# A change to a kernel

A Trainium2 kernel in Tile. Each change is traced through the code before it is run; then its result is given, and at the end why.

## The inputs

From the reference program:

~~~python
D_MODEL = 1024
BATCH = 1
SEQ = 1024
DEPTH = 1
DEC_BATCH = 8
DEC_SEQ = 4
PAST_LEN = 8192
PAGE_SIZE = 128
D_MIX = D_MODEL
D_SSD = D_MIX // 2
SSD_HEAD_DIM = 64
SSD_HEADS = D_SSD // SSD_HEAD_DIM
SSD_GROUPS = 2
SSD_STATE = 128
SSD_CONV_W = 4
SSD_CHUNK = 128
SSD_CONV_DIM = D_SSD + 2 * SSD_GROUPS * SSD_STATE
D_S5 = D_MIX - D_SSD
S5_CH = 16
S5_GROUPS = D_S5 // S5_CH
S5_STATE = 64
S5_DT_MIN = 0.001
S5_DT_MAX = 0.1
SSD_DT_MIN = 0.001
SSD_DT_MAX = 0.1
D_FF = -(-8 * D_MODEL // (3 * 256)) * 256
IN_PROJ = D_SSD + SSD_CONV_DIM + SSD_HEADS + D_S5
N_ADA = 6
EPS = 1e-6
kernel_name = "hymba_ssd_s5_adaln_decode_step"
~~~

The reference program's inputs, by name, type and shape:

~~~text
x_prompt: float32 [1, 1024, 1024]
x_sample: float32 [8, 4, 1024]
c_prompt: float32 [1, 1024]
c_sample: float32 [8, 1024]
state_ssd: float32 [1, 8, 8, 64, 128]
state_conv: float32 [1, 8, 3, 1024]
state_s5_re: float32 [1, 8, 32, 64]
state_s5_im: float32 [1, 8, 32, 64]
w_ada: float32 [1, 1024, 6144]
b_ada: float32 [1, 6144]
norm1_g: float32 [1, 1024]
w_in: float32 [1, 1024, 2056]
conv_w: float32 [1, 4, 1024]
conv_b: float32 [1, 1024]
ssd_dt_bias: float32 [1, 8]
ssd_A_log: float32 [1, 8]
ssd_D: float32 [1, 8]
ssd_norm_g: float32 [1, 512]
s5_A_re: float32 [1, 32, 64]
s5_A_im: float32 [1, 32, 64]
s5_log_step: float32 [1, 32]
s5_B_re: float32 [1, 32, 64, 16]
s5_B_im: float32 [1, 32, 64, 16]
s5_C_re: float32 [1, 32, 16, 64]
s5_C_im: float32 [1, 32, 16, 64]
s5_D: float32 [1, 512]
w_glu: float32 [1, 512, 512]
b_glu: float32 [1, 512]
w_out: float32 [1, 1024, 1024]
norm2_g: float32 [1, 1024]
w_ffn_gate: float32 [1, 1024, 2816]
w_ffn_up: float32 [1, 1024, 2816]
w_ffn_down: float32 [1, 2816, 1024]
w_ada_f: float32 [1024, 2048]
b_ada_f: float32 [2048]
normf_g: float32 [1024]
~~~

## The kernel

This version passes the check below. Parts that the changes do not touch are left out, as marked.

~~~python
import numpy as np
import concourse.bass as bass
from concourse import mybir
F32 = mybir.dt.float32
F32R = mybir.dt.float32r
I32 = mybir.dt.int32
AF = mybir.ActivationFunctionType
ALU = mybir.AluOpType
PSUM = bass.MemoryType.PSUM
DRAM = bass.MemoryType.DRAM
BL = ((0, 384), (384, 384), (768, 288))
NF = 22
GROUPS = (4, 4, 4, 4, 3, 3)
CST = {}
_o = 0
for _n, _w in (("ident", 128), ("mle", 128), ("sel", 9), ("smq", 2), ("msle", 32), ("msgt", 32),
               ("mgt", 128), ("dmask", 16), ("same", 8), ("scmask", 64)):
    CST[_n] = (_o, _w)
    _o += _w
    if _n == "msgt":
        CST1 = _o
CSTW = _o
PAR = {}
_o = 0
for _n, _w in (("b_ada", 64), ("gs", 64), ("conv_w", 32), ("conv_b", 8), ("D", 4), ("norm_g", 4), ("b_glu", 4),
               ("s5_D", 4), ("dt_bias", 8), ("A_log", 8), ("cT", 72),
               ("h0re", 128), ("h0im", 128), ("cs", 192)):
    PAR[_n] = (_o, _w)
    _o += _w
    if _n == "A_log":
        PAR1 = _o
PARW = _o
EXP_C = [1.0 / 5040, 1.0 / 720, 1.0 / 120, 1.0 / 24, 1.0 / 6, 0.5, 1.0]
MAGIC = 12582912.0
MAN = {mybir.EngineType.PE}
MAN0 = {mybir.EngineType.PE, mybir.EngineType.DVE, mybir.EngineType.Activation, mybir.EngineType.Pool}
def build(tc, nc, A, O):
    V, S, G, T, SY = nc.vector, nc.scalar, nc.gpsimd, nc.tensor, nc.sync
    mult, add, sub = ALU.mult, ALU.add, ALU.subtract
    uid = [0]
    def nm(p):
        uid[0] += 1
        return f"{p}_{uid[0]}"
    stack = []
    def pool(name, side="left", **k):
        p = tc.tile_pool(name=name, bufs=k.pop("bufs", 1), side=side, **k)
        h = p.__enter__()
        stack.append((name, p))
        return h
    def close(name):
        for i in range(len(stack) - 1, -1, -1):
            if stack[i][0] == name:
                stack.pop(i)[1].__exit__(None, None, None)
                return
    cp = pool("const")
    st = pool("stream")
    ub = pool("ub")
    s5c = pool("s5c", side="right")
    pap = pool("psa", space=PSUM)
    phase = {}
    def psum_phase(n, mm, ps):
        if phase:
            close("ps" + phase["n"])
        phase.update(n=n, mm=mm, ps=ps, pool=pool("ps" + n, space=PSUM))
# ... lines 65 to 67 left out
    def store(o, i):
        return S.dma_start(o, i)
    def dma(o, i):
        if anchor[0] is None:
            return SY.dma_start(o, i)
        with tc.issue_after(anchor[0].ins):
            return SY.dma_start(o, i)
    def tl(p, shape, tag, dt=F32, bufs=1):
        return p.tile(shape, dt, tag=tag, name=nm(tag), bufs=bufs)
    def ps(shape=(128, 512)):
        return phase["pool"].tile(list(shape), F32, tag="ps", name=nm("ps"), bufs=phase["ps"])
    def psm():
        return phase["pool"].tile([128, 512], F32, tag="mm", name=nm("mm"), bufs=phase["mm"])
    def tt(e, o, a, b, op):
        e.tensor_tensor(o, a, b, op)
    def ts(o, a, s1, s2=None, o0=mult, o1=add, e=None):
        if s2 is None:
            (e or V).tensor_scalar(o, a, s1, None, o0)
        else:
            (e or V).tensor_scalar(o, a, s1, s2, o0, o1)
    def stt(o, a, s, b, o0, o1):
        V.scalar_tensor_tensor(o, a, s, b, o0, o1)
    def act(o, a, f, bias=0.0, scale=1.0):
        S.activation(o, a, f, bias=bias, scale=scale)
    def mm(o, l, r, start=True, stop=True):
        T.matmul(o, l, r, start=start, stop=stop)
    cst = tl(cp, [128, CST1], "cst")
# ... lines 95 to 97 left out
    C = {n: cst[:, o:o + w] if o < CST1 else cst2[:, o - CST1:o - CST1 + w] for n, (o, w) in CST.items()}
    P = {n: par[:, o:o + w] if o < PAR1 else par2[:, o - PAR1:o - PAR1 + w] for n, (o, w) in PAR.items()}
    ones = tl(cp, [128, 128], "ones")
# ... lines 101 to 104 left out
    mod = tl(cp, [128, 64, 9], "mod")
    def raw_tile():
        return tl(st, [128, 2048], "raw", bufs=2)
    def split_w(raw, lo_eng):
        out = []
        for h in range(2):
            hi = tl(st, [128, 1024], "wh", F32R, bufs=2)
            lo = tl(st, [128, 1024], "wl", F32R, bufs=2)
            r = raw[:, 1024 * h:1024 * h + 1024]
            act(hi, r, AF.Copy)
            tt(lo_eng[h] if type(lo_eng) is tuple else lo_eng, lo, r, hi.bitcast(F32), sub)
            out.append((hi, lo))
        return out
    def pair(src, lo_eng=G):
        raw = raw_tile()
        dma(raw, src)
        return split_w(raw, lo_eng)
    def group(o, wk, rk):
        n = len(wk)
        for s in range(3):
            for k in range(n):
                w = wk[k][1 if s == 2 else 0]
                r = rk[k][1 if s == 1 else 0]
                mm(o, w, r, start=(s == 0 and k == 0), stop=(s == 2 and k == n - 1))
    def ada_load(m0, n, p, tag, bufs):
        raw = tl(p, [128, 1024 * n], tag, bufs=bufs).rearrange("p (k c) -> p k c", k=8)
        ld = dma(raw, A["w_ada"][m0 // 2].rearrange("p (k c) -> p k c", c=256)[:, :, 128 * (m0 % 2):128 * (m0 % 2 + n)])
        return raw, ld
    def ada_mm(raw, n, pt="pa"):
        pa = pap.tile([128, 512], F32, tag=pt, name=nm("pa"), bufs=1)
        for kk in range(2):
            for j in range(4):
                mm(pa[32 * j:32 * j + 32, 0:128 * n], cs[:, 2 * j + kk, :], raw[:, 2 * j + kk, :],
                   start=(kk == 0), stop=(kk == 1))
        sb = tl(cp, [128, 256], "adasb", bufs=2)
        act(sb[:, 0:128 * n], pa[:, 0:128 * n], AF.Copy)
        return pa, sb
    def ada_fin(m0, n, pa, sb):
        for h in range(n):
            mm(pa[:, 256 + 16 * h:265 + 16 * h], sb[:, 128 * h:128 * h + 128], C["sel"])
        o = pa[:, 256:256 + 16 * n].rearrange("p (h r) -> p h r", r=16)[:, :, 0:9]
        d = mod[:, m0:m0 + n, :]
        sh = [128, n, 9]
        if n == 1:
            ts(d, o, c1[:, m0:m0 + 1], P["gs"][:, m0:m0 + 1], add, mult)
        else:
            tt(V, d, o, c1[:, m0:m0 + n].unsqueeze(2).to_broadcast(sh), add)
            tt(V, d, d, P["gs"][:, m0:m0 + n].unsqueeze(2).to_broadcast(sh), mult)
    def ada(m0, n, p, tag, bufs, pt="pa"):
        raw, ld = ada_load(m0, n, p, tag, bufs)
        ada_fin(m0, n, *ada_mm(raw, n, pt))
        return ld
    ada_next = [16]
    def ada_more(n):
        for _ in range(n):
            if ada_next[0] < 64:
                ada(ada_next[0], 1, st, "arw", 1)
                ada_next[0] += 1
    ada_raw = [None]
    ada_open = [None]
    def ada_a():
        m = ada_next[0]
        if ada_raw[0] is not None:
            ada_open[0] = (m, 1) + ada_mm(ada_raw[0], 1)
            m = ada_next[0] = m + 1
        ada_raw[0] = ada_load(m, 1, st, "arw", 1)[0] if m < 64 else None
    def ada_b():
        ada_fin(*ada_open[0])
    def rsqrt(o, ssq, n, scale):
        ms = tl(cp, [128, 9], "rq_m", bufs=2)[:, 0:n]
        t = tl(cp, [128, 9], "rq_t", bufs=2)[:, 0:n]
        it = tl(cp, [128, 9], "rq_i", I32, bufs=2)[:, 0:n]
        ts(ms, ssq, scale, 1e-6, mult, add)
        V.tensor_scalar(it, ms.bitcast(I32), 1, None, ALU.logical_shift_right)
        V.tensor_scalar(it, it, -1, 0x5F3759DF, mult, add)
        y = it.bitcast(F32)
        for r in range(3):
            stt(t, y, -0.5, y, mult, mult)
            tt(V, t, t, ms, mult)
            stt(o if r == 2 else y, t, 1.5, y, add, mult)
    def nbt(pt="nb"):
        return pap.tile([128, 512], F32, tag=pt, name=nm("nb"), bufs=1)
    def rstd_bcast(accs, w, pt):
        p1 = nbt(pt)
        n = -(-w // 128)
        for c in range(n):
            for i, acc in enumerate(accs):
                mm(p1[:, 384 + 2 * c:385 + 2 * c], acc[:, 128 * c:128 * c + 128], ones[:, 0:1],
                   start=(i == 0), stop=(i == len(accs) - 1))
        rs = tl(cp, [128, 3], "rs", bufs=2)[:, 0:n]
        rsqrt(rs, p1[:, 384:384 + 2 * n].rearrange("p (c z) -> p c z", z=2)[:, :, 0], n, 1.0 / 1024)
        for c in range(n):
            mm(p1[:, 128 * c:128 * c + 128], rs[:, c:c + 1].to_broadcast([128, 128]), ident)
        return p1
    def norm_mod(b, k, d, x, rstd, ia, ib, w):
        wp = w if b < 2 else 256
        stt(d[:, 0:wp], x[:, 0:wp], mod[:, ia + k, 0:1], rstd[:, 0:wp], mult, mult)
        if b == 2:
            a = mod[:, ia + k, 1:9].unsqueeze(2).to_broadcast([128, 8, 4])
            bb = mod[:, ib + k, 1:9].unsqueeze(2).to_broadcast([128, 8, 4])
            dv = d[:, 256:288].rearrange("p (b l) -> p b l", l=4)
            tt(V, d[:, 256:288], x[:, 256:288], rstd[:, 256:288], mult)
            tt(V, dv, dv, a, mult)
            tt(V, dv, dv, bb, add)
    def bias_hl(b, k, d, ib, hi, lo, w, full, e):
        wp = w if b < 2 else 256
        bs = mod[:, ib + k, 0:1]
        if full:
            act(d[:, 0:wp], d[:, 0:wp], AF.Identity, bias=bs)
            act(hi, d, AF.Copy)
            tt(e, lo, d, hi.bitcast(F32), sub)
        else:
            act(hi, d, AF.Identity, bias=bs)
            stt(lo, d, bs, hi.bitcast(F32), add, sub)
    def sq_acc(acc, src, w, first, e, p=None, bufs=2):
        if first:
            if w % 128:
                V.memset(acc[:, w:384], 0.0)
            act(acc[:, 0:w], src, AF.Square)
        else:
            sq = tl(p or cp, [128, 384], "sq", bufs=bufs)
            act(sq[:, 0:w], src, AF.Square)
            tt(e, acc[:, 0:w], acc[:, 0:w], sq[:, 0:w], add)
    def ub_tiles(b):
        w = BL[b][1]
        return (tl(ub, [128, 8, w], f"uh{b}", F32R), tl(ub, [128, 8, w], f"ul{b}", F32R))
    xp = pool("xp")
    wdt = tl(xp, [128, 8, 32], "wdt")
    xTv = A["xT"].rearrange("k p t -> p k t")
    XB = []
    AR = []
    def ada_ld(k):
        raw = tl(xp, [128, 2048], "araw", bufs=3).rearrange("p (k c) -> p k c", k=8)
        for h in range(2):
            m = k + 8 * h
            ld = dma(raw[:, :, 128 * h:128 * h + 128],
                     A["w_ada"][m // 2].rearrange("p (k c) -> p k c", c=256)[:, :, 128 * (m % 2):128 * (m % 2) + 128])
        AR.append(raw)
        return ld
    def x_ld(b):
        c0, w = BL[b]
        xb = tl(xp, [128, 8, w], f"xb{b}")
        for h in range(4):
            dma(xb[:, 2 * h:2 * h + 2, :], xTv[:, 2 * h:2 * h + 2, c0:c0 + w])
        XB.append(xb)
    x_ld(0)
    dma(par, A["par"][:, 0:PAR1])
# ... lines 252 to 266 left out
    def ada_do(k, fin):
        if fin:
            pa, sb = ast[k]
            for h in range(2):
                mm(pa[:, 256 + 16 * h:265 + 16 * h], sb[:, 128 * h:128 * h + 128], C["sel"])
            o = pa[:, 256:288].rearrange("p (h r) -> p h r", r=16)[:, :, 0:9]
            d, c, g = mod[:, k:k + 9:8, :], c1[:, k:k + 9:8], P["gs"][:, k:k + 9:8]
            sh = [128, 2, 9]
            tt(V, d, o, c.unsqueeze(2).to_broadcast(sh), add)
            tt(V, d, d, g.unsqueeze(2).to_broadcast(sh), mult)
        else:
            ast[k] = ada_mm(AR[k], 2)
    def prep_a(b, k):
        c0, w = BL[b]
        xk = XB[b][:, k, :]
        tt(G if b == 2 else V, xk, xk, RB[b], mult)
    def prep_m(b, k):
        xk = XB[b][:, k, :]
        wp = BL[b][1] if b < 2 else 256
        ak, bk = mod[:, 8 + k, :], mod[:, k, :]
        if b == 1:
            act(xk, xk, AF.Identity, bias=bk[:, 0:1], scale=ak[:, 0:1])
        else:
            ts(xk[:, 0:wp], xk[:, 0:wp], ak[:, 0:1], bk[:, 0:1])
        if b == 2:
            dv = xk[:, 256:288].rearrange("p (b l) -> p b l", l=4)
            for v, op in ((ak, mult), (bk, add)):
                tt(V, dv, dv, v[:, 1:9].unsqueeze(2).to_broadcast([128, 8, 4]), op)
    def prep_h(b, k):
        act(U[b][0][:, k, :], XB[b][:, k, :], AF.Copy)
    def prep_l(b, k):
        tt(V if b == 1 else G, U[b][1][:, k, :], XB[b][:, k, :], U[b][0][:, k, :].bitcast(F32), sub)
    og = {}
    def u_mm(b, k):
        w = BL[b][1]
        for hh, p in ((0, 0), (0, 2), (1, 0), (1, 2), (0, 1), (1, 1)):
            mm(og[hh, b][:, 0:w], W0[hh][1 if p == 2 else 0][:, 128 * k:128 * k + 128],
               U[b][1 if p == 1 else 0][:, k, :], start=(k == 0 and p == 0), stop=(k == 7 and p == 1))
    def dt_mm(b, k):
        for j in range(3):
            n = 32 if b == 2 and j == 2 else 128
            mm(pd[32 * j:32 * j + 32, 128 * b:128 * b + n], wdt[:, k, :], XB[b][:, k, 128 * j:128 * j + n],
               start=(k == 0 and b == 0), stop=(k == 7 and b == 2))
    sacc = {}
    def stat_sq(b, k0, k1):
        c0, w = BL[b]
        if k0 == 0:
            sacc[b] = [tl(xp, [128, 384], "acc", bufs=4) for e in range(2)]
        for k in range(k0, k1):
            e = (0, 1, 0, 1, 0, 1, 0, 0)[k]
            sq_acc(sacc[b][e], XB[b][:, k, :], w, k < 2, (V, G)[e], xp, 4)
        if k1 == 8:
            tt(V, sacc[b][0], sacc[b][0], sacc[b][1], add)
    def stat_mm(b):
        for c in range(3):
            mm(PQ[2][:, 384 + 6 * b + 2 * c:385 + 6 * b + 2 * c], sacc[b][0][:, 128 * c:128 * c + 128], ones[:, 0:1])
    def stat_r(b, n):
        rs = tl(cp, [128, 9], "rs", bufs=2)[:, 0:3 * n]
        rsqrt(rs, PQ[2][:, 384 + 6 * b:384 + 6 * b + 6 * n].rearrange("p (c z) -> p c z", z=2)[:, :, 0], 3 * n, 1.0 / 1024)
        return rs
    def stat_b(b, rs):
        w = BL[b][1]
        for c in range(3):
            mm(PQ[b][:, 128 * c:128 * c + 128], rs[:, c:c + 1].to_broadcast([128, 128]), ident)
        xk = XB[b][:, 0, :]
        tt(V, xk, xk, PQ[b][:, 0:w], mult)
        rb = tl(xp, [128, w], f"rb{b}")
        act(rb, PQ[b][:, 0:w], AF.Copy)
        RB.append(rb)
        og[1, b] = ps()
    RB = []
    U = [ub_tiles(b) for b in range(3)]
    dtraw = tl(cp, [128, 9, 8], "dtraw")
    with tc.manual_schedule(engines=MAN0):
        V.memset(cs, 0.0)
        act(cs, cs, AF.Silu)
        PQ = [ps() for b in range(3)]
        for b in range(3):
            og[0, b] = psm()
        pd = nbt()
        for b in range(2):
            stat_sq(b, 0, 8)
            stat_mm(b)
        tt(V, c1, P["b_ada"], C["scmask"], add)
        act(cs[:, :, 0:9], P["cT"].rearrange("p (k r) -> p k r", r=9), AF.Silu)
        rs = stat_r(0, 2)
        W0 = split_w(raw0, (V, G))
        ada_do(0, False)
        stat_b(0, rs[:, 0:3])
        ada_do(0, True)
        prep_m(0, 0)
        prep_h(0, 0)
        stat_b(1, rs[:, 3:6])
        prep_m(1, 0)
        prep_h(1, 0)
        prep_l(0, 0)
        prep_l(1, 0)
        prep_a(0, 1)
        prep_a(1, 1)
        u_mm(0, 0)
        stat_sq(2, 0, 2)
        ada_do(1, False)
        u_mm(1, 0)
        stat_sq(2, 2, 8)
        ada_do(1, True)
        dt_mm(0, 0)
        dt_mm(1, 0)
        prep_m(1, 1)
        prep_h(1, 1)
        prep_m(0, 1)
        ada_do(2, False)
        prep_h(0, 1)
        prep_l(1, 1)
        prep_l(0, 1)
        prep_a(0, 2)
        prep_a(1, 2)
        stat_mm(2)
        ada_do(2, True)
        rs = stat_r(2, 1)
        for k in range(1, 11):
            n, m = k + 1, k - 3
            if k < 8:
                u_mm(0, k)
            if n < 8:
                prep_m(1, n)
                prep_h(1, n)
                prep_m(0, n)
            if k < 6:
                ada_do(k + 2, False)
            if k < 8:
                u_mm(1, k)
            if k == 1:
                stat_b(2, rs)
            if 0 <= m + 1 < 8:
                prep_m(2, m + 1)
# ... lines 402 to 416 left out
            if k < 6:
                ada_do(k + 2, True)
            if m >= 0:
                u_mm(2, m)
                dt_mm(2, m)
    og = [og[hh, b] for hh in range(2) for b in range(3)]
    pt = nbt("pa")
    for b in range(3):
        nj = 3 if b < 2 else 2
        ds = tl(cp, [128, 384], "sq", bufs=2)[:, 0:128]
        V.memset(ds, 0.0)
        act(ds[0:32 * nj, :], pd[0:32 * nj, 128 * b:128 * b + 128], AF.Copy)
        if b == 2:
            V.tensor_copy(ds[64:96, :].rearrange("p (j t) -> p j t", j=4),
                          pd[64:96, 256:288].unsqueeze(1).to_broadcast([32, 4, 32]))
        T.transpose(pt[:, 128 * b:128 * b + 128], ds, ident)
    for b in range(3):
        V.tensor_copy(dtraw[:, 3 * b:3 * b + 3, :],
                      pt[:, 128 * b:128 * b + 96].rearrange("p (j r) -> p j r", r=32)[:, :, 0:8])
    close("xp")
    dt = tl(cp, [128, 9, 8], "dt")
    dA = tl(cp, [128, 9, 8], "dA")
    dec = tl(cp, [128, 9, 8], "dec")
    eAt = tl(cp, [128, 64], "eAt")
    eAs = tl(cp, [128, 64], "eAs")
    tmp = tl(st, [128, 1024], "arw")
    xq, e1, z1, z2 = (tmp[:, 72 * i:72 * i + 72].rearrange("p (c h) -> p c h", h=8) for i in range(4))
    def bc9(a):
        return a.unsqueeze(1).to_broadcast([128, 9, 8])
# ... lines 446 to 470 left out
    p1 = nbt("pa")
# ... lines 472 to 483 left out
    def s16(tag):
        return tl(s5c, [128, 16], tag)
# ... lines 486 to 512 left out
    PIC = 3.1415925
# ... lines 514 to 540 left out
    tt(V, fim, ta, tn, mult)
    def cmul(e, ore, oim, ar, ai, br, bi, t1, t2, conj=False):
        tt(e, t1, ar, br, mult)
        tt(e, t2, ai, bi, mult)
        tt(e, ore, t1, t2, add if conj else sub)
        tt(e, t1, ar, bi, mult)
        tt(e, t2, ai, br, mult)
        tt(e, oim, t1, t2, sub if conj else add)
    pt1 = tl(s5c, [128, 4, 16], "pt1")
    pt2 = tl(s5c, [128, 4, 16], "pt2")
    def pwr(lo, hi):
        return pw[:, lo:hi, 0, :], pw[:, lo:hi, 1, :]
    def powmul(lo, n, base):
        a = pwr(lo - base, lo - base + n)
        o = pwr(lo, lo + n)
        sh = [128, n, 16]
        br = pw[:, base, 0, :].unsqueeze(1).to_broadcast(sh)
        bi = pw[:, base, 1, :].unsqueeze(1).to_broadcast(sh)
        cmul(V, o[0], o[1], a[0], a[1], br, bi, pt1[:, 0:n], pt2[:, 0:n])
# ... lines 560 to 570 left out
    def unit(re, im):
        tt(V, ta, re, re, mult)
        tt(V, tb, im, im, mult)
        tt(V, ta, ta, tb, add)
        ts(ta, ta, -0.5, 1.5)
        tt(V, re, re, ta, mult)
        tt(V, im, im, ta, mult)
    def csq(ore, oim, re, im):
        tt(V, ta, re, re, mult)
        tt(V, tb, im, im, mult)
        tt(V, tn, re, im, mult)
        tt(V, ore, ta, tb, sub)
        ts(oim, tn, 2.0)
# ... lines 584 to 605 left out
    u5d = drp.tile([4, 128, 1152], F32, tag="u5d", name="u5d")
    kd = drp.tile([4, 128, 240], F32, tag="kd", name="kd")
    xad = drp.tile([8, 128, 1056], F32, tag="xad", name="xad")
    zd = drp.tile([2, 128, 1056], F32, tag="zd", name="zd")
    ygd = drp.tile([512, 8, 136], F32, tag="ygd", name="ygd")
    def s5_params(q):
# ... lines 612 to 615 left out
        BT = tl(s5, [128, 2, 4, 128], "BT", bufs=2)
# ... lines 617 to 629 left out
        CP = tl(s5, [128, 2, 4, 9, 16], "CP", bufs=2)
# ... lines 631 to 643 left out
        BD = tl(s5, [128, 2, 4, 32], "BD")
# ... lines 645 to 652 left out
        ks = tl(s5, [128, 240], "ks")
# ... lines 654 to 661 left out
        W = tl(s5, [128, 2, 4, 128], "W", bufs=2)
# ... lines 663 to 673 left out
    def s5_run(q, prm):
# ... lines 675 to 698 left out
        H = tl(s5, [128, 2, 4, 137], "H")
# ... lines 700 to 730 left out
    def wk8(w):
        return [(w[0][:, 128 * k:128 * k + 128], w[1][:, 128 * k:128 * k + 128]) for k in range(8)]
    def in_group(w, b):
        o = psm()
        uh, ul = U[b]
        group(o[:, 0:BL[b][1]], wk8(w), [(uh[:, k, :], ul[:, k, :]) for k in range(8)])
        return o
# ... lines 738 to 777 left out
    def z_tile(m, w):
        for b, (c0, wd) in enumerate(BL):
            o = in_group(w, b)
            zs = tl(cp, [128, 384], "sq", bufs=2)
            act(zs[:, 0:wd], o[:, 0:wd], AF.Silu)
            dma(zd[m][:, c0:c0 + wd], zs[:, 0:wd])
        ada_more(2)
# ... lines 785 to 788 left out
    ws = pair(A["w_in"][1], V)
# ... lines 790 to 795 left out
    ws = pair(A["w_in"][2], G)
# ... lines 797 to 807 left out
        ws = pair(A["w_in"][4 + i], G)
# ... lines 809 to 822 left out
    ws = pair(A["w_in"][3], G)
    def z_unit(h, b):
        c0, wd = BL[b]
        o = in_group(ws[h], b)
        act(yT[:, 2 + h, c0:c0 + wd], o[:, 0:wd], AF.Copy)
    ST = {}
    def ct(c, shape, tag, bufs):
        if c == 8:
            return tl(sd, shape, tag + "8")
        return tl(sd, shape, tag, bufs=bufs)
    def ssd_r(c, eng):
# ... lines 834 to 839 left out
        for g in range(2):
            r = []
            for p, d in enumerate((dAh.bitcast(F32), dAl) if c < 8 else (dA,)):
                R = tl(sd, [128, 4, 128], "R", F32R if c < 8 else F32, bufs=4)[0:n, :, 0:n]
# ... lines 844 to 847 left out
    def turn(o, x):
        if o.shape[0] == 128:
            T.transpose(o, x, ident)
        else:
            mm(o, x, ident)
    def ssd_a(c):
# ... lines 854 to 856 left out
        E = []
# ... lines 858 to 948 left out
    def y_gate(c, Ec):
        d = yT[:, :, 128 * c:128 * c + Ec.shape[2]]
        tt(G, d, d, Ec, mult)
    HS = {}
    def smp_load(q):
        for b in range(4 * q, 4 * q + 4):
            HS[b] = tl(sd, [128, 512], "hs", bufs=4)
            dma(HS[b], A["h0T"][b])
    def smp_out(q):
# ... lines 958 to 963 left out
        pos = s["po"] = tl(sd, [128, 512], "pos")
        act(pos, po, AF.Copy)
        for j in range(4):
            h3 = HS[4 * q + j].rearrange("p (h q) -> p h q", q=64)
            b = 4 * q + j
            tt(G, h3, h3, eAs[:, 8 * b:8 * b + 8].unsqueeze(2).to_broadcast([128, 8, 64]), mult)
    def smp_turn(q):
        s = ST[8]
        pt = ps()
        for m in range(4):
            T.transpose(pt[:, 128 * m:128 * m + 128], s["po"][:, 128 * m:128 * m + 128], ident)
        pv = pt.rearrange("p (m c) -> p m c", m=4)
        ev = s["Ec"][:, :, 16 * q:16 * q + 16].rearrange("p m (j l) -> p m j l", l=4)
        for l in range(4):
            tt(V, ev[:, :, :, l], ev[:, :, :, l], pv[:, :, 16 * q + l:16 * q + l + 109:36], mult)
    def smp_state(q):
# ... lines 980 to 982 left out
        for g in range(2):
            for j in range(4):
                r = slice(32 * j, 32 * j + 32)
                mm(pst[j][:, 256 * g:256 * g + 256], Bm[r, g],
                   s["Xd"][r, 4 * g:4 * g + 4].rearrange("p h q -> p (h q)"))
        for j in range(4):
            hb = HS.pop(4 * q + j)
            tt(V, hb, hb, pst[j], add)
            dma(O["ssds"][4 * q + j], hb)
    MX = [ub_tiles(b) for b in range(3)]
    def natural(gq, b):
        n = 48 if b < 2 else 32
        return gq[:, :, 8 + 48 * b:8 + 48 * b + n].rearrange("p i n -> p n i")
    def glu_load(q):
        GQ[q] = tl(gl, [128, 8, 136], "gq")
        dma(GQ[q], ygd[128 * q:128 * q + 128])
    GQ = {}
    def glu_in(q):
        gq = GQ.pop(q)
        for b in range(3):
            wp = 384 if b < 2 else 256
            mh, ml_ = MX[b]
            parts = [(natural(gq, b), slice(0, wp), 8)]
            if b == 2:
                parts.append((gq[:, 0:4, 0:8].rearrange("p l n -> p n l"), slice(256, 288), 4))
            for src, sl, r in parts:
                hi = mh[:, q, sl].rearrange("p (n r) -> p n r", r=r)
                lo = ml_[:, q, sl].rearrange("p (n r) -> p n r", r=r)
                act(hi, src, AF.Copy)
                tt(G, lo, src, hi.bitcast(F32), sub)
        if q < 3:
            glu_load(q + 1)
    def glu_unit(wg, m, b):
        wv = [(wg[m // 2][0][:, 512 * (m % 2) + 128 * k:512 * (m % 2) + 128 * k + 128],
               wg[m // 2][1][:, 512 * (m % 2) + 128 * k:512 * (m % 2) + 128 * k + 128]) for k in range(4)]
        c0, w = BL[b]
        mh, ml_ = MX[b]
        o = psm()
        group(o[:, 0:w], wv, [(mh[:, k, :], ml_[:, k, :]) for k in range(4)])
        sg = tl(gl, [128, 384], "sg", bufs=2)[:, 0:w]
        act(sg, o[:, 0:w], AF.Sigmoid, bias=P["b_glu"][:, m:m + 1])
        gf = tl(gl, [128, 384], "gf", bufs=2)[:, 0:w]
        tt(V, gf, mh[:, m, :].bitcast(F32), ml_[:, m, :].bitcast(F32), add)
        tt(V, gf, gf, sg, mult)
        act(mh[:, 4 + m, :], gf, AF.Copy)
        tt(G, ml_[:, 4 + m, :], gf, mh[:, 4 + m, :].bitcast(F32), sub)
    GN = {}
    def gn_sq(b):
        c0, w = BL[b]
        GN[b] = []
        for g in range(2):
            acc = tl(gl, [128, 384], "gac", bufs=2)
            for i in range(2):
                sq_acc(acc, yT[:, 2 * g + i, c0:c0 + w], w, i == 0, V)
            GN[b].append(acc)
    def gn_stat(b):
        p1 = nbt()
        for g in range(2):
            for c in range(3):
                i = 6 * g + 2 * c
                mm(p1[:, 384 + i:385 + i], GN[b][g][:, 128 * c:128 * c + 128], ones[:, 0:1])
        rs = tl(gl, [128, 6], "grs", bufs=2)
        rsqrt(rs, p1[:, 384:396].rearrange("p (c z) -> p c z", z=2)[:, :, 0], 6, 1.0 / 256)
        GN[b] = rs
    def gn_out(b, g):
        c0, w = BL[b]
        mh, ml_ = MX[b]
        rs = GN[b]
        pb = nbt()
        for c in range(3):
            mm(pb[:, 128 * c:128 * c + 128], rs[:, 3 * g + c:3 * g + c + 1].to_broadcast([128, 128]), ident)
        for i in range(2):
            m = 2 * g + i
            gf = tl(gl, [128, 384], "gf", bufs=2)[:, 0:w]
            stt(gf, yT[:, m, c0:c0 + w], P["norm_g"][:, m:m + 1], pb[:, 0:w], mult, mult)
            act(mh[:, m, :], gf, AF.Copy)
            tt(G, ml_[:, m, :], gf, mh[:, m, :].bitcast(F32), sub)
    GU = [(m, b) for b in range(3) for m in range(4)]
    def glus(wg, n):
        for _ in range(n):
            glu_unit(wg, *GU.pop(0))
    PG, PV = [G] * 4, [G, V, G, V]
    with tc.manual_schedule(engines=MAN):
        ada_a()
        glu_load(0)
# ... lines 1068 to 1084 left out
        act(yT[:, 2:4, :], yT[:, 2:4, :], AF.Silu)
        y_gate(0, HS.pop("Ec"))
        glu_in(0)
        ada_a()
# ... lines 1089 to 1155 left out
    psum_phase("3", 6, 0)
    x2p = pool("x2", side="right")
    x2 = tl(x2p, [128, 8, 1056], "x2")
    acc2 = [tl(x2p, [128, 384], "acc2", bufs=4) for b in range(3)]
    def residual(o, m, b, ig, c0=None, w=None):
        if c0 is None:
            c0, w = BL[b]
        wp = w if b < 2 else 256
        d = x2[:, m, c0:c0 + wp]
        stt(d, o[:, 0:wp], mod[:, ig + m, 0:1], d, mult, add)
        if b == 2:
            tmp = tl(x2p, [128, 8, 4], "rtmp", bufs=2)
            tt(V, tmp, o[:, 256:288].rearrange("p (b l) -> p b l", l=4),
               mod[:, ig + m, 1:9].unsqueeze(2).to_broadcast([128, 8, 4]), mult)
            ds_ = x2[:, m, 1024:1056].rearrange("p (b l) -> p b l", l=4)
            tt(V, ds_, ds_, tmp, add)
    def out_group(w, m, b):
        c0, wd = BL[b]
        o = psm()
        group(o[:, 0:wd], wk8(w), [(MX[b][0][:, k, :], MX[b][1][:, k, :]) for k in range(8)])
        residual(o, m, b, 16)
        sq_acc(acc2[b], x2[:, m, c0:c0 + wd], wd, m == 0, V)
    hp = pool("hp")
    VV = []
    def norm2(b):
        c0, w = BL[b]
        pb = rstd_bcast([acc2[b]], w, ("nb", "pa")[b % 2])
        vh, vl = ub_tiles(b)
        VV.append((vh, vl))
        for k in range(8):
            if k % 2 == 0:
                t2 = tl(hp, [128, 1056], ("hh", "hl")[k // 2 % 2], F32, bufs=5)
            t = t2[:, 384 * (k % 2):384 * (k % 2) + w]
            norm_mod(b, k, t, x2[:, k, c0:c0 + w], pb, 32, 24, w)
            bias_hl(b, k, t, 24, vh[:, k, :], vl[:, k, :], w, b == 2 or k % 2 == 0, G)
    anchor[0] = xst
    for i in range(4):
        ws = pair(A["w_out"][i])
        for hh in range(2):
            dma(x2[:, 2 * i + hh, :], A["xT"][2 * i + hh])
        for b in range(3):
            for hh in range(2):
                out_group(ws[hh], 2 * i + hh, b)
            if i == 3:
                norm2(b)
    yTv = O["yT"].rearrange("k p t -> p k t")
    def final_norm(i, b, accs, c0, w, nd):
        with tc.high_priority():
            pb = rstd_bcast(accs, w, ("nb", "pa")[i % 2])
        rb = tl(x2p, [128, 384], "rbf")[:, 0:w]
        act(rb, pb[:, 0:w], AF.Copy)
        wp = w if b < 2 else 256
        for k in range(8):
            d = x2[:, k, c0:c0 + w]
            if k % 8 in (1, 4, 6):
                tt(G, d, d, rb, mult)
            else:
                tt(V, d, d, pb[:, 0:w], mult)
            if i == 3 and k % 2:
                ts(d, d, mod[:, 56 + k, 0:1], mod[:, 48 + k, 0:1])
            else:
                act(d[:, 0:wp], d[:, 0:wp], AF.Identity, bias=mod[:, 48 + k, 0:1], scale=mod[:, 56 + k, 0:1])
            if b == 2:
                dv = d[:, 256:288].rearrange("p (b l) -> p b l", l=4)
                for q, op in ((56, mult), (48, add)):
                    tt(V, dv, dv, mod[:, q + k, 1:9].unsqueeze(2).to_broadcast([128, 8, 4]), op)
            if k % nd == nd - 1:
                ks = slice(k + 1 - nd, k + 1)
                dma(yTv[:, ks, c0:c0 + w], x2[:, ks, c0:c0 + w])
    f0 = 0
    for gi, gn in enumerate(GROUPS):
        last = gi == len(GROUPS) - 1
        hts = []
        for f in range(f0, f0 + gn):
            wgt, wup = pair(A["w_gu"][f])
            hh_ = tl(hp, [128, 1056], "hh", F32R, bufs=5)
            hl_ = tl(hp, [128, 1056], "hl", F32R, bufs=5)
            for b, (c0, w) in enumerate(BL):
                rk = [(VV[b][0][:, k, :], VV[b][1][:, k, :]) for k in range(8)]
                og = psm()
                group(og[:, 0:w], wk8(wgt), rk)
                ou = psm()
                group(ou[:, 0:w], wk8(wup), rk)
                sg = tl(hp, [128, 384], "sgt", bufs=2)[:, 0:w]
                act(sg, og[:, 0:w], AF.Silu)
                tt(V, sg, sg, ou[:, 0:w], mult)
                act(hh_[:, c0:c0 + w], sg, AF.Copy)
                tt(V, hl_[:, c0:c0 + w], sg, hh_[:, c0:c0 + w].bitcast(F32), sub)
            hts.append((hh_, hl_))
            ada_more(2 if f < 4 else 1)
        f0 += gn
        if last:
            ws = []
            for i, n in enumerate((2, 1)):
                raw = raw_tile()
                dma(raw[:, 0:1024 * n], A[f"w_dn{gi}"][:, 2048 * i:2048 * i + 1024 * n])
                for hh in range(n):
                    if i == 0:
                        hi = tl(hp, [128, 1056], "hh", F32R, bufs=5)[:, 0:1024]
                        lo = tl(hp, [128, 1056], "hl", F32R, bufs=5)[:, 0:1024]
                    else:
                        hi = tl(st, [128, 1024], "wh", F32R, bufs=2)
                        lo = tl(st, [128, 1024], "wl", F32R, bufs=2)
                    r = raw[:, 1024 * hh:1024 * hh + 1024]
                    act(hi, r, AF.Copy)
                    tt(G, lo, r, hi.bitcast(F32), sub)
                    ws.append((hi, lo))
            for i, (b, c0, w) in enumerate(((2, 768, 288), (0, 0, 384), (1, 384, 256), (1, 640, 128))):
                accs = [tl(x2p, [128, 384], "acc2", bufs=4) for _ in range(2)]
                for m in range(8):
                    wv = []
                    for k in range(gn):
                        q, o_ = divmod(128 * (gn * m + k), 1024)
                        wv.append((ws[q][0][:, o_:o_ + 128], ws[q][1][:, o_:o_ + 128]))
                    o = psm()
                    group(o[:, 0:w], wv, [(x[0][:, c0:c0 + w], x[1][:, c0:c0 + w]) for x in hts])
                    with tc.high_priority():
                        residual(o, m, b, 40, c0, w)
                        sq_acc(accs[m % 2], x2[:, m, c0:c0 + w], w, m < 2, V if m % 2 else G)
                final_norm(i, b, accs, c0, w, 1 if i < 3 else 4)
            break
        for i in range(4):
            raw = raw_tile()
            dma(raw[:, 0:256 * gn], A[f"w_dn{gi}"][i])
            hi = tl(st, [128, 1024], "wh", F32R, bufs=2)
            lo = tl(st, [128, 1024], "wl", F32R, bufs=2)
            act(hi[:, 0:256 * gn], raw[:, 0:256 * gn], AF.Copy)
            tt(G, lo[:, 0:256 * gn], raw[:, 0:256 * gn], hi[:, 0:256 * gn].bitcast(F32), sub)
            for hh in range(2):
                m = 2 * i + hh
                off = 128 * gn * hh
                wv = [(hi[:, off + 128 * k:off + 128 * k + 128], lo[:, off + 128 * k:off + 128 * k + 128])
                      for k in range(gn)]
                for b, (c0, w) in enumerate(BL):
                    o = psm()
                    group(o[:, 0:w], wv, [(x[0][:, c0:c0 + w], x[1][:, c0:c0 + w]) for x in hts])
                    residual(o, m, b, 40)
    for n, p in reversed(stack):
        p.__exit__(None, None, None)
OUTS = dict(yT=(8, 128, 1056), ssdp=(128, 512), ssds=(8, 128, 512), convp=(128, 8, 3), convs=(128, 8, 8, 3),
            s5p=(128, 2, 16), s5s=(128, 2, 16, 8))
def pack(I):
    f = np.float32
    I = {k: np.asarray(v) for k, v in I.items()}
    A = {}
# ... lines 1301 to 1304 left out
    def tiles(w, kt):
        n = w.shape[1] // 128
        t = w.reshape(kt, 128, n, 128).transpose(2, 1, 0, 3).reshape(n, 128, kt * 128)
        return t
    def pairs(t):
        n = t.shape[0] // 2
        return t.reshape(n, 2, 128, t.shape[2]).transpose(0, 2, 1, 3).reshape(n, 128, -1)
# ... lines 1312 to 1322 left out
    f0 = 0
    for gi, gn in enumerate(GROUPS):
        t = tiles(dn[128 * f0:128 * (f0 + gn)], gn)
        A[f"w_dn{gi}"] = pairs(t) if gi < len(GROUPS) - 1 else t.transpose(1, 0, 2).reshape(128, -1)
        f0 += gn
    A["h0T"] = I["state_ssd"][0].transpose(0, 3, 1, 2).reshape(8, 128, 512)
    def gp(a):
        r = a.shape[2:]
        a = a.reshape(16, 2, 64, *r)
        return np.moveaxis(a, 0, 2).reshape(128, 16, *r)
# ... lines 1333 to 1336 left out
    def col(v):
        return v.reshape(-1, 128).T
    gs = np.ones((128, 64), f)
    gs[:, 8:16] = col(I["norm1_g"][0])
    gs[:, 32:40] = col(I["norm2_g"][0])
    gs[:, 56:64] = col(I["normf_g"])
    c9 = np.concatenate([I["c_prompt"], I["c_sample"]], 0)
    p = dict(
# ... lines 1345 to 1347 left out
        D=np.repeat(I["ssd_D"][0].reshape(4, 2), 64, 1).T,
# ... lines 1349 to 1358 left out
    def put(n, v):
        o, w = CST[n]
        c[0:v.shape[0], o:o + w] = v
# ... lines 1362 to 1386 left out
    def ungp(a):
        r = a.shape[2:]
        return np.moveaxis(a.reshape(2, 64, 16, *r), 2, 0).reshape(32, 64, *r)
# ... lines 1390 to 1394 left out
def kernel(**inputs):
    import concourse.bacc as _bacc
    import concourse.tile as _tile
    from concourse.bass_utils import run_bass_kernel_spmd as _run
    arrays = pack(inputs)
    nc = _bacc.Bacc("TRN2", target_bir_lowering=False, num_devices=1)
    A = {n: nc.dram_tensor(n, a.shape, F32, kind="ExternalInput").ap() for n, a in arrays.items()}
    O = {n: nc.dram_tensor(n, s, F32, kind="ExternalOutput").ap() for n, s in OUTS.items()}
    with _tile.TileContext(nc, schedule_with_timeline_sim=True) as tc:
        build(tc, nc, A, O)
    r = _run(nc, [arrays], core_ids=[0])
    return unpack(r.results[0])
~~~

## The check

Each version is built for the chip and then run in the instruction-level simulator with its race detector on. The run must end, and the outputs must be finite and agree with the reference within bounds. A version can fail by a data race, a semaphore race, a deadlock, NaN or inf, wrong values, a read of memory that it has not written, or a refusal by the build. The simulator fills memory that was never written with NaN and refuses most reads of bytes that still belong to an earlier tile. Tile gives a tile its slot at its first write; tiles of one tag take their slots in the order in which the code first writes them, while other ready work may be reordered; a deadlock over slots is found when the kernel is built.

## Change 1, to the kernel above

~~~diff
--- before.py
+++ after.py
@@ -10,7 +10,7 @@
 DRAM = bass.MemoryType.DRAM
 BL = ((0, 384), (384, 384), (768, 288))
 NF = 22
-GROUPS = (4, 4, 4, 4, 3, 3)
+GROUPS = (4, 4, 4, 3, 3, 4)
 CST = {}
 _o = 0
 for _n, _w in (("ident", 128), ("mle", 128), ("sel", 9), ("smq", 2), ("msle", 32), ("msgt", 32),
@@ -170,32 +170,40 @@
         ada_raw[0] = ada_load(m, 1, st, "arw", 1)[0] if m < 64 else None
     def ada_b():
         ada_fin(*ada_open[0])
-    def rsqrt(o, ssq, n, scale):
+    def rsqrt(o, ssq, n, scale, table=False):
         ms = tl(cp, [128, 9], "rq_m", bufs=2)[:, 0:n]
         t = tl(cp, [128, 9], "rq_t", bufs=2)[:, 0:n]
         it = tl(cp, [128, 9], "rq_i", I32, bufs=2)[:, 0:n]
         ts(ms, ssq, scale, 1e-6, mult, add)
-        V.tensor_scalar(it, ms.bitcast(I32), 1, None, ALU.logical_shift_right)
-        V.tensor_scalar(it, it, -1, 0x5F3759DF, mult, add)
         y = it.bitcast(F32)
-        for r in range(3):
+        if table:
+            act(t, ms, AF.Sqrt)
+            V.reciprocal(y, t)
+        else:
+            V.tensor_scalar(it, ms.bitcast(I32), 1, None, ALU.logical_shift_right)
+            V.tensor_scalar(it, it, -1, 0x5F3759DF, mult, add)
+        for r in (2,) if table else range(3):
             stt(t, y, -0.5, y, mult, mult)
             tt(V, t, t, ms, mult)
             stt(o if r == 2 else y, t, 1.5, y, add, mult)
     def nbt(pt="nb"):
         return pap.tile([128, 512], F32, tag=pt, name=nm("nb"), bufs=1)
-    def rstd_bcast(accs, w, pt):
+    def rstd(accs, w, pt, table=False):
         p1 = nbt(pt)
         n = -(-w // 128)
         for c in range(n):
             for i, acc in enumerate(accs):
                 mm(p1[:, 384 + 2 * c:385 + 2 * c], acc[:, 128 * c:128 * c + 128], ones[:, 0:1],
                    start=(i == 0), stop=(i == len(accs) - 1))
-        rs = tl(cp, [128, 3], "rs", bufs=2)[:, 0:n]
-        rsqrt(rs, p1[:, 384:384 + 2 * n].rearrange("p (c z) -> p c z", z=2)[:, :, 0], n, 1.0 / 1024)
+        rs = tl(cp, [128, 4], "rs", bufs=2)[:, 0:n]
+        rsqrt(rs, p1[:, 384:384 + 2 * n].rearrange("p (c z) -> p c z", z=2)[:, :, 0], n, 1.0 / 1024, table)
+        return p1, rs, n
+    def spread(p1, rs, n):
         for c in range(n):
             mm(p1[:, 128 * c:128 * c + 128], rs[:, c:c + 1].to_broadcast([128, 128]), ident)
         return p1
+    def rstd_bcast(accs, w, pt):
+        return spread(*rstd(accs, w, pt))
     def norm_mod(b, k, d, x, rstd, ia, ib, w):
         wp = w if b < 2 else 256
         stt(d[:, 0:wp], x[:, 0:wp], mod[:, ia + k, 0:1], rstd[:, 0:wp], mult, mult)
@@ -334,6 +342,9 @@
         act(rb, PQ[b][:, 0:w], AF.Copy)
         RB.append(rb)
         og[1, b] = ps()
+    def warm(n):
+        for _ in range(n):
+            mm(og[0, 2][:, 0:128], ones, ones)
     RB = []
     U = [ub_tiles(b) for b in range(3)]
     dtraw = tl(cp, [128, 9, 8], "dtraw")
@@ -347,6 +358,8 @@
         for b in range(2):
             stat_sq(b, 0, 8)
             stat_mm(b)
+            if b == 0:
+                warm(12)
         tt(V, c1, P["b_ada"], C["scmask"], add)
         act(cs[:, :, 0:9], P["cT"].rearrange("p (k r) -> p k r", r=9), AF.Silu)
         rs = stat_r(0, 2)
@@ -371,6 +384,7 @@
         ada_do(1, True)
         dt_mm(0, 0)
         dt_mm(1, 0)
+        warm(4)
         prep_m(1, 1)
         prep_h(1, 1)
         prep_m(0, 1)
@@ -1012,6 +1026,8 @@
                 tt(G, lo, src, hi.bitcast(F32), sub)
         if q < 3:
             glu_load(q + 1)
+    bg2 = tl(cp, [128, 4], "bg2")
+    ts(bg2, P["b_glu"], 0.5)
     def glu_unit(wg, m, b):
         wv = [(wg[m // 2][0][:, 512 * (m % 2) + 128 * k:512 * (m % 2) + 128 * k + 128],
                wg[m // 2][1][:, 512 * (m % 2) + 128 * k:512 * (m % 2) + 128 * k + 128]) for k in range(4)]
@@ -1020,7 +1036,8 @@
         o = psm()
         group(o[:, 0:w], wv, [(mh[:, k, :], ml_[:, k, :]) for k in range(4)])
         sg = tl(gl, [128, 384], "sg", bufs=2)[:, 0:w]
-        act(sg, o[:, 0:w], AF.Sigmoid, bias=P["b_glu"][:, m:m + 1])
+        act(sg, o[:, 0:w], AF.Tanh, bias=bg2[:, m:m + 1], scale=0.5)
+        act(sg, sg, AF.Copy, 0.5, 0.5)
         gf = tl(gl, [128, 384], "gf", bufs=2)[:, 0:w]
         tt(V, gf, mh[:, m, :].bitcast(F32), ml_[:, m, :].bitcast(F32), add)
         tt(V, gf, gf, sg, mult)
@@ -1199,29 +1216,26 @@
             if i == 3:
                 norm2(b)
     yTv = O["yT"].rearrange("k p t -> p k t")
-    def final_norm(i, b, accs, c0, w, nd):
-        with tc.high_priority():
-            pb = rstd_bcast(accs, w, ("nb", "pa")[i % 2])
-        rb = tl(x2p, [128, 384], "rbf")[:, 0:w]
-        act(rb, pb[:, 0:w], AF.Copy)
+    def final_mul(k, pb, rb, c0, w, on_g):
+        d = x2[:, k, c0:c0 + w]
+        if on_g:
+            tt(G, d, d, rb, mult)
+        else:
+            tt(V, d, d, pb[:, 0:w], mult)
+    def final_add(b, k, c0, w, on_v, nd):
         wp = w if b < 2 else 256
-        for k in range(8):
-            d = x2[:, k, c0:c0 + w]
-            if k % 8 in (1, 4, 6):
-                tt(G, d, d, rb, mult)
-            else:
-                tt(V, d, d, pb[:, 0:w], mult)
-            if i == 3 and k % 2:
-                ts(d, d, mod[:, 56 + k, 0:1], mod[:, 48 + k, 0:1])
-            else:
-                act(d[:, 0:wp], d[:, 0:wp], AF.Identity, bias=mod[:, 48 + k, 0:1], scale=mod[:, 56 + k, 0:1])
-            if b == 2:
-                dv = d[:, 256:288].rearrange("p (b l) -> p b l", l=4)
-                for q, op in ((56, mult), (48, add)):
-                    tt(V, dv, dv, mod[:, q + k, 1:9].unsqueeze(2).to_broadcast([128, 8, 4]), op)
-            if k % nd == nd - 1:
-                ks = slice(k + 1 - nd, k + 1)
-                dma(yTv[:, ks, c0:c0 + w], x2[:, ks, c0:c0 + w])
+        d = x2[:, k, c0:c0 + w]
+        if on_v:
+            ts(d[:, 0:wp], d[:, 0:wp], mod[:, 56 + k, 0:1], mod[:, 48 + k, 0:1])
+        else:
+            act(d[:, 0:wp], d[:, 0:wp], AF.Identity, bias=mod[:, 48 + k, 0:1], scale=mod[:, 56 + k, 0:1])
+        if b == 2:
+            dv = d[:, 256:288].rearrange("p (b l) -> p b l", l=4)
+            for q, op in ((56, mult), (48, add)):
+                tt(V, dv, dv, mod[:, q + k, 1:9].unsqueeze(2).to_broadcast([128, 8, 4]), op)
+        if k % nd == nd - 1:
+            ks = slice(k + 1 - nd, k + 1)
+            dma(yTv[:, ks, c0:c0 + w], x2[:, ks, c0:c0 + w])
     f0 = 0
     for gi, gn in enumerate(GROUPS):
         last = gi == len(GROUPS) - 1
@@ -1245,34 +1259,101 @@
             ada_more(2 if f < 4 else 1)
         f0 += gn
         if last:
+            dm = tl(cp, [128, 1], "dm")
+            act(dm, hts[-1][0][:, 1055:1056].bitcast(F32), AF.Square)
+            act(dm, dm, AF.Sqrt)
             ws = []
-            for i, n in enumerate((2, 1)):
+            spare = [t.rearrange("p k t -> p (k t)") for t in ub_tiles(0)]
+            for i in range(2):
                 raw = raw_tile()
-                dma(raw[:, 0:1024 * n], A[f"w_dn{gi}"][:, 2048 * i:2048 * i + 1024 * n])
-                for hh in range(n):
-                    if i == 0:
-                        hi = tl(hp, [128, 1056], "hh", F32R, bufs=5)[:, 0:1024]
-                        lo = tl(hp, [128, 1056], "hl", F32R, bufs=5)[:, 0:1024]
+                dma(raw, A[f"w_dn{gi}"][:, 2048 * i:2048 * i + 2048])
+                for hh in range(2):
+                    q = 2 * i + hh
+                    if q < 2:
+                        hi, lo = (tl(st, [128, 1024], t, F32R, bufs=2) for t in ("wh", "wl"))
                     else:
-                        hi = tl(st, [128, 1024], "wh", F32R, bufs=2)
-                        lo = tl(st, [128, 1024], "wl", F32R, bufs=2)
+                        hi, lo = (t[:, 1024 * (q - 2):1024 * (q - 2) + 1024] for t in spare)
                     r = raw[:, 1024 * hh:1024 * hh + 1024]
                     act(hi, r, AF.Copy)
                     tt(G, lo, r, hi.bitcast(F32), sub)
                     ws.append((hi, lo))
-            for i, (b, c0, w) in enumerate(((2, 768, 288), (0, 0, 384), (1, 384, 256), (1, 640, 128))):
-                accs = [tl(x2p, [128, 384], "acc2", bufs=4) for _ in range(2)]
-                for m in range(8):
-                    wv = []
-                    for k in range(gn):
-                        q, o_ = divmod(128 * (gn * m + k), 1024)
-                        wv.append((ws[q][0][:, o_:o_ + 128], ws[q][1][:, o_:o_ + 128]))
-                    o = psm()
-                    group(o[:, 0:w], wv, [(x[0][:, c0:c0 + w], x[1][:, c0:c0 + w]) for x in hts])
-                    with tc.high_priority():
+            pieces = ((0, 0, 512), (2, 768, 288), (1, 512, 256))
+            on_g = ((0, 2, 4, 6, 7,), (0, 2, 4, 6, 7,), (1, 4, 6,))
+            on_v = ((), (2, 6,), (3, 5, 7,))
+            pend, nrm = None, {}
+            sqt = tl(ub, [128, 8, 384], "uh1").rearrange("p k t -> p (k t)").rearrange("p (m t) -> p m t", t=512)
+            acct = tl(ub, [128, 8, 384], "ul1").rearrange("p k t -> p (k t)").rearrange("p (m t) -> p m t", t=512)
+            rbt = tl(ub, [128, 8, 288], "uh2").rearrange("p k t -> p (k t)")
+            def norm_a():
+                i, accs, w = pend
+                nrm[i] = rstd(accs, w, ("nb", "pa")[i % 2], True)
+            def norm_b():
+                i, accs, w = pend
+                pb = spread(*nrm[i])
+                rb = rbt[:, 512 * i:512 * i + w]
+                act(rb, pb[:, 0:w], AF.Copy)
+                nrm[i] = pb, rb
+            def norm_m(k):
+                i, accs, w = pend
+                final_mul(k, *nrm[i], pieces[i][1], w, k in on_g[i])
+            def norm_o(k):
+                i, accs, w = pend
+                final_add(*pieces[i][:1], k, *pieces[i][1:], k in on_v[i], (1, 1, 2)[i])
+            with tc.manual_schedule(engines=MAN0):
+                for i, (b, c0, w) in enumerate(pieces):
+                    accs = [acct[:, 2 * i + e] for e in range(2)]
+                    adds = []
+                    hk = ((0, 2), (2, 4), (3, 5))[i]
+                    for m in range(8):
+                        wv = []
+                        for k in range(gn):
+                            q, o_ = divmod(128 * (gn * m + k), 1024)
+                            wv.append((ws[q][0][:, o_:o_ + 128], ws[q][1][:, o_:o_ + 128]))
+                        o = psm()
+                        group(o[:, 0:w], wv, [(x[0][:, c0:c0 + w], x[1][:, c0:c0 + w]) for x in hts])
+                        if pend and m == hk[0]:
+                            norm_a()
+                        if pend and m == hk[1]:
+                            norm_b()
                         residual(o, m, b, 40, c0, w)
-                        sq_acc(accs[m % 2], x2[:, m, c0:c0 + w], w, m < 2, V if m % 2 else G)
-                final_norm(i, b, accs, c0, w, 1 if i < 3 else 4)
+                        xm = x2[:, m, c0:c0 + w]
+                        if m < 2:
+                            if w % 128:
+                                V.memset(accs[m][:, w:384], 0.0)
+                            act(accs[m][:, 0:w], xm, AF.Square)
+                        elif i == 2 and m >= 6:
+                            accs.append(sqt[:, m - 2])
+                            act(accs[-1][:, 0:w], xm, AF.Square)
+                        else:
+                            act(sqt[:, m - 2, 0:w], xm, AF.Square)
+                            adds.append((V if m % 2 else G, accs[m % 2][:, 0:w], sqt[:, m - 2, 0:w]))
+                        while len(adds) > (2 if m < 7 else 0):
+                            e, a, q = adds.pop(0)
+                            tt(e, a, a, q, add)
+                        if pend:
+                            for k in range(8):
+                                if ((9, 9, 9, 9, 9, 9, 9, 9), (4, 4, 4, 5, 5, 6, 6, 7), (5, 5, 6, 6, 7, 7, 9, 9))[i][k] == m:
+                                    norm_m(k)
+                            for k in range(8):
+                                if ((9, 9, 9, 9, 9, 9, 9, 9), (5, 5, 6, 6, 6, 7, 7, 7), (6, 6, 7, 7, 9, 9, 9, 9))[i][k] == m:
+                                    norm_o(k)
+                    if i == 2:
+                        for k in range(8):
+                            if ((9, 9, 9, 9, 9, 9, 9, 9), (4, 4, 4, 5, 5, 6, 6, 7), (5, 5, 6, 6, 7, 7, 9, 9))[i][k] > 7:
+                                norm_m(k)
+                        for k in (4, 5, 6, 7)[:0]:
+                            norm_o(k)
+                        old, pend = pend, (i, accs, w)
+                        norm_a()
+                        pend = old
+                        for k in (4, 5, 6, 7)[0:]:
+                            norm_o(k)
+                    pend = (i, accs, w)
+                norm_b()
+                for k in range(8):
+                    norm_m(k)
+                for k in (0, 1, 2, 3, 4, 5, 6, 7):
+                    norm_o(k)
             break
         for i in range(4):
             raw = raw_tile()
~~~

### Trace

**1. The diff, hunk by hunk.**
- `GROUPS` becomes (4,4,4,3,3,4). It sets the `w_dn*` shapes and the number of `hh`/`hl` tiles per group.
- `rsqrt` gains `table`: ACT Sqrt, DVE reciprocal, one Newton step on `rq_m`, `rq_t`, `rq_i`.
- `rstd_bcast` is split into `rstd` and `spread`; tag `rs` is asked for at width 4.
- `warm(n)` adds matmuls into `og[0, 2]` (tag `mm`), 12 and then 4.
- `bg2` is new in `cp`; Sigmoid becomes Tanh and an affine Copy.
- `final_norm` becomes `final_mul` and `final_add`.
- The last group gets `dm` in `cp`, weights in `wh`/`wl` and `uh0`/`ul0`, scratch in `uh1`/`ul1`/`uh2`, three pieces and a manual schedule over PE, DVE, ACT and Pool.

**2. Group sizes.** 4+4+4+3+3+4 = 22 = `NF`. Does the packing follow? `pack` loops over the same `GROUPS`, and the last array is [128, 8·512] = [128, 4096]. The loads take `2048 * i:2048 * i + 2048` for i = 0, 1, which ends at 4096. `divmod(128 * (4*m + k), 1024)`: m=0,k=0 gives (0,0); m=4,k=0 gives (2,0); m=7,k=3 gives 3968, so (3,896). `ws` holds four pairs. Groups 3 and 4 load `256 * 3` = 768 columns of a [4,128,768] array. `ada_more` depends on f only, and groups 0 to 2 are as before, so `mod` 40 to 47 exist at the first down projection.

**3. hh/hl slots.** There are five slots. Group 4 holds three tiles and group 5 needs four. The third tile of group 5 waits for group 4's down matmuls, which the code writes earlier and which need nothing from group 5. The last weights no longer use these tags. No cycle.

**4. warm.** `mm(og[0, 2][:, 0:128], ones, ones)` is the first write of that tile, now ahead of `og[0, 0]`. Do slots suffice? The three `psm()` tiles are all live together in the passing code, so three slots exist whatever their order. Does the product leak into results? `u_mm(2, 0)` runs at k=3, since m = k-3, and starts with `start=(k == 0 and p == 0)`. Both warm calls come before it. The Trainium skill's PSUM page says `first_mm` clears the bank's bits and overwrites, and that PSUM writes of matmuls land in issue order. `ones` is already an operand of `stat_mm(0)` just ahead. `og` is still the dict at both calls. Closed.

**5. rsqrt with the table.** `ms` = mean + 1e-6 > 0; `t` = sqrt(ms); `y` = 1/t is written into `it` through an F32 view of the same width; then t = -0.5·y², t·ms, and (t+1.5)·y into `o`. `for r in (2,)` takes `o`. This is a correct Newton step, and it shrinks the Sqrt table's error. All operands are SBUF fp32. In the default path the three-step loop is unchanged.

**6. rstd with four columns.** For w=512, n=4: sums go to columns 384, 386, 388, 390; the read is `p1[:, 384:392]`. `spread` then writes 384:512 for c=3 over them. Is the sum still needed? `ts(ms, ssq, ...)` read it earlier, and `spread` consumes `rs`, which follows that read. `rs` at width 4 shares a tag with the [128, 9] tile, so it does not grow. Several accs per column run start, middle, stop before the next column starts, so no open group loses its bits.

**7. Sigmoid replacement.** tanh(0.5x + 0.5b) with `bg2` = 0.5·b; then `act(sg, sg, AF.Copy, 0.5, 0.5)` maps to bias 0.5, scale 0.5: 0.5·tanh + 0.5 = sigmoid(x+b). `bg2` is written in full by the vector engine before the units, and `b_glu` lies within `PAR1`. Is an immediate bias with Copy legal? The Trainium skill's ScalarE page gives `func(scale * in + bias)` with immediate scale and bias. The second activation's in-place read has a Tile dependency. No printed line contradicts it.

**8. Borrowed buffers.** `spare` takes tags `uh0`/`ul0`, one slot each, after `VV[0]`. The last readers of `VV[0]` are the gate and up groups of f=21, earlier in the code. Spare is written in columns 0:2048 for q=2,3 and read only there. q=0,1 take both `wh` slots, and no later tile asks for them. `sqt`/`acct` have 3072 floats, viewed [6,512]: indices m-2 = 0..5 and 2i+e = 0..5. `rbt` has 2304 floats; the highest use is 1024+256 = 1280. `VV[1]` and `VV[2]` are likewise finished before. `dm` is written from `hts[-1]` column 1055, which the b=2 piece wrote; nothing reads it.

**9. Unwritten reads in the accumulators.** Pieces 0:512, 768:1056 and 512:768 cover 1056 columns. For w=288 `rstd` reads 384 columns; `V.memset(accs[m][:, w:384], 0.0)` at m=0,1 writes the tail. For w=512 and 256 no tail is read. In piece 2 the extra accs `sqt[:, 4]` and `sqt[:, 5]` are written 0:256 and read 0:256. Are adds all flushed? At m=7 the bound is 0, so the list empties, also in piece 2, where m=7 appends nothing. Squares 2 to 7 are each counted once.

**10. Piece 1, finishing piece 0.** m=2: `norm_a`; m=4: `norm_b`, then multiplies k=0,1,2; m=5: k=3,4 and outputs 0,1; m=6: multiplies 5,6, outputs 2,3,4; m=7: multiply 7, outputs 5,6,7. Each output follows its multiply. Piece 2: `norm_a` at 3, `norm_b` at 5, multiplies 0..5 by m=7, then 6,7 in the tail; outputs 0..3 in the loop, 4..7 in the tail. The swap `old, pend` calls `norm_a` for piece 2 and restores piece 1 before its outputs. The last loops handle piece 2 with nd=2, storing pairs (0,1) to (6,7). Starred arguments unpack to b, k, c0, w in order; b=2 still treats columns 256:288 with sample modulation.

**11. Deadlock in the manual block.** Each engine keeps code order. Could a slot wait point forward? Tag `nb` serves pieces 0 and 2; the last read of piece 0's tile is multiply k=7 in piece 1, before piece 2's `norm_a`. Piece 1 uses `pa`. `rs` and the `rq_*` tags have two slots, with uses finished in order. `psm` has six slots, each read by the following `residual`. Every wait points backwards in code order.

**12. Engines and banks.** Pool receives only `x2`, `rb`, `sqt`, `acct` and weights, all SBUF; PSUM operands go to DVE and ACT. ACT copying `pb` beside DVE reading it shares a bank, and Tile orders same-bank accesses of two engines. A 512-column fp32 output is exactly one 2 KiB bank.

**13. Space.** `bg2` and `dm` are a few bytes per partition each; `rbf` is gone, and the borrowed tags keep their sizes. Growth is small.

**14. Weighing.** No certain or possible fault has appeared. The riskiest new access is the overwrite of `p1` columns 384:512, closed by `ts(ms, ssq, scale, 1e-6, mult, add)` preceding `spread`. The remaining doubt is the Copy with immediate bias and an unseen space margin. The forecast is a pass.

Verdict before the run: it passes the check (chance of passing: 83 in 100).

### Result

The version passed the check.

## Why change 1 passed

A near version produced NaN or inf:

~~~text
output 0 (1, 1024, 1024): relative error nan (under 2e-2 is asked for); farthest at (0, 0, 512): nan for -20.073036193847656; 327680 of 1048576 elements are not finite
output 1 (8, 4, 1024): relative error nan (under 2e-2 is asked for); farthest at (0, 0, 512): nan for 3.3559510707855225; 16384 of 32768 elements are not finite
output 2 (1, 1, 8, 64, 128): relative error 7.717e-06 (under 2e-2 is asked for); farthest at (0, 0, 7, 63, 60): 0.3615929186344147 for 0.3615857660770416
output 3 (1, 8, 8, 64, 128): relative error 2.285e-06 (under 2e-2 is asked for); farthest at (0, 7, 7, 15, 25): 5.189908504486084 for 5.189924240112305
[cut]
~~~

From that version to this one (the hunks that bear on the fault; 5 others are left out):

~~~diff
--- before.py
+++ after.py
@@ -1294,14 +1297,12 @@
                 i, accs, w = pend
                 final_mul(k, *nrm[i], pieces[i][1], w, k in on_g[i])
-            def norm_o(k, mul=True):
+            def norm_o(k):
                 i, accs, w = pend
-                if mul:
-                    norm_m(k)
-                final_add(*pieces[i][:1], k, *pieces[i][1:], k in on_v[i], (1, 1, 1, 4)[i])
+                final_add(*pieces[i][:1], k, *pieces[i][1:], k in on_v[i], (1, 1, 2)[i])
             with tc.manual_schedule(engines=MAN0):
                 for i, (b, c0, w) in enumerate(pieces):
-                    accs = [tl(x2p, [128, 384], "acc2", bufs=4) for _ in range(2)]
+                    accs = [acct[:, 2 * i + e] for e in range(2)]
                     adds = []
-                    hk = ((0, 2, 3), (2, 4, 5), (2, 4, 5), (5, 7, 8))[i]
+                    hk = ((0, 2), (2, 4), (3, 5))[i]
                     for m in range(8):
                         wv = []
@@ -1321,28 +1322,31 @@
                                 V.memset(accs[m][:, w:384], 0.0)
                             act(accs[m][:, 0:w], xm, AF.Square)
-                        elif i == 3 and m >= 6:
-                            accs.append(tl(x2p, [128, 128], "acc3", bufs=2))
+                        elif i == 2 and m >= 6:
+                            accs.append(sqt[:, m - 2])
                             act(accs[-1][:, 0:w], xm, AF.Square)
                         else:
-                            sq = tl(cp, [128, 384], "sq", bufs=2)
-                            act(sq[:, 0:w], xm, AF.Square)
-                            adds.append((V if m % 2 else G, accs[m % 2][:, 0:w], sq[:, 0:w]))
-                        while len(adds) > (1 if m < 7 else 0):
+                            act(sqt[:, m - 2, 0:w], xm, AF.Square)
+                            adds.append((V if m % 2 else G, accs[m % 2][:, 0:w], sqt[:, m - 2, 0:w]))
+                        while len(adds) > (2 if m < 7 else 0):
                             e, a, q = adds.pop(0)
                             tt(e, a, a, q, add)
                         if pend:
                             for k in range(8):
-                                if ((0, 0, 1, 2, 3, 3, 4, 5), (0, 0, 1, 2, 3, 3, 4, 5), (0, 0, 1, 2, 3, 3, 4, 5), (0, 0, 0, 0, 1, 1, 1, 1))[i][k] + hk[2] == m:
+                                if ((9, 9, 9, 9, 9, 9, 9, 9), (4, 4, 4, 5, 5, 6, 6, 7), (5, 5, 6, 6, 7, 7, 9, 9))[i][k] == m:
+                                    norm_m(k)
+                            for k in range(8):
+                                if ((9, 9, 9, 9, 9, 9, 9, 9), (5, 5, 6, 6, 6, 7, 7, 7), (6, 6, 7, 7, 9, 9, 9, 9))[i][k] == m:
                                     norm_o(k)
-                    if i == 3:
+                    if i == 2:
                         for k in range(8):
-                            norm_m(k)
-                        for k in (0, 1, 2, 3, 4, 5, 6, 7)[:2]:
-                            norm_o(k, False)
+                            if ((9, 9, 9, 9, 9, 9, 9, 9), (4, 4, 4, 5, 5, 6, 6, 7), (5, 5, 6, 6, 7, 7, 9, 9))[i][k] > 7:
+                                norm_m(k)
+                        for k in (4, 5, 6, 7)[:0]:
+                            norm_o(k)
                         old, pend = pend, (i, accs, w)
                         norm_a()
                         pend = old
-                        for k in (0, 1, 2, 3, 4, 5, 6, 7)[2:]:
-                            norm_o(k, False)
+                        for k in (4, 5, 6, 7)[0:]:
+                            norm_o(k)
                     pend = (i, accs, w)
                 norm_b()
~~~

The easiest place to break is the hand-written schedule that ends each piece inside the next: every `k` needs one `norm_m` and one `norm_o`. For piece 0 the rows `(4, 4, 4, 5, 5, 6, 6, 7)` and `(5, 5, 6, 6, 6, 7, 7, 7)` stay below 8. For piece 1 the 9s are caught after the loop by the `> 7` test (`norm_m` 6 and 7) and by `for k in (4, 5, 6, 7)[0:]` (`norm_o`). Piece 2 is finished by the last loops.

The near version matched `(0, 0, 1, 2, 3, 3, 4, 5)` plus `hk[2]` = 5 against m in 0..7. That gives 5, 5, 6, 7, 8, 8, 9, 10, so k = 4..7 never ran for its first two pieces. Its `pieces` line is not printed; in the order of the kernel before the change these are columns 768:1056 and 0:384, and the counts below agree. Only its `i == 3` branch had a tail, and that served the third piece. Four k are 512 features: (256 + 384) · 512 = 327680 and 32 · 512 = 16384, exactly the counts in the message, which names feature 512 first. Those stores never happened, so the output kept the simulator's NaN fill. The rule, that each output element must be stored, comes from the code; the NaN fill is stated by the check.

The trace in hindsight. The forecast was right. Step 10 decided it: its trip-by-trip count of multiplies and outputs is correct. Step 11 is false in "the last read of piece 0's tile is multiply k=7": `on_g[0]` holds 7, so that multiply reads `rb`; the last reader of `pb` is k=5, at m=6 of piece 1. The order before piece 2's `norm_a` still holds. Step 8 is false in "nothing reads it": `act(dm, dm, AF.Sqrt)` reads `dm`, after the Square wrote it. Step 5's "All operands are SBUF fp32" overlooks `ssq`, which `ts(ms, ssq, scale, 1e-6, mult, add)` reads from `p1` in PSUM, as it did before the change; the operands of the new table lines are in SBUF. The result settles step 14's doubts for the build and simulator: the Copy with an immediate bias is accepted and the space suffices. On a chip: not run.

To carry over. When deferred work is triggered by comparing table values with a loop counter, list for every piece which indices fire inside the loop and which a tail catches, and check that each output tile is stored.
